# A change to a kernel

A Trainium2 kernel in Tile. Each change is traced through the code before it is run; then its result is given, and at the end why.

## The inputs

From the reference program:

~~~python
D_MODEL = 1024
BATCH = 1
SEQ = 2048
DEPTH = 2
N_MEM = 256
N_MIXERS = 2
N_A = (DEPTH + 1) // 2
N_B = DEPTH // 2
MIX_WIDTH = D_MODEL
MEM_HEADS = 4
MEM_HEAD_DIM = MIX_WIDTH // 4 // MEM_HEADS
MEM_WIDTH = MEM_HEADS * MEM_HEAD_DIM
MIXER_WIDTH = MIX_WIDTH - MEM_WIDTH
GLA_HEADS = 4
GLA_DV = MIXER_WIDTH // GLA_HEADS
GLA_DK = GLA_DV // 2
GLA_HK = GLA_HEADS * GLA_DK
GLA_GATE_RANK = 16
GLA_GATE_TAU = 16.0
GLA_CHUNK = 64
GLA_IN = 2 * GLA_HK + MIXER_WIDTH + GLA_GATE_RANK + MEM_WIDTH + MIX_WIDTH
DIL_GROUPS = ((128, 1), (512, 4), (2048, 16))
DIL_HEADS = 6
DIL_HEAD_DIM = MIXER_WIDTH // DIL_HEADS
DIL_IN = len(DIL_GROUPS) * 3 * MIXER_WIDTH + MEM_WIDTH + MIX_WIDTH
ROPE_THETA = 500000.0
ROPE_DIM = DIL_HEAD_DIM // 4
NORM_EPS = 1e-6
kernel_name = "hybrid_gla_dilated_memxattn"
_drawn_inputs = setup_inputs
def setup_inputs(seed: int = 0) -> dict:
    key = jax.random.key(seed)
    ks = jax.random.split(key, 16)
    f32 = jnp.float32
    nrm = lambda k, shape, scale: jax.random.normal(k, shape, f32) * scale
    return {
        "x": nrm(ks[0], (BATCH, SEQ, D_MODEL), 1.0),
        "mem": nrm(ks[1], (BATCH, N_MEM, D_MODEL), 1.0),
        "mem_norm_w": 1.0 + nrm(ks[2], (D_MODEL,), 0.02),
        "norm_w": 1.0 + nrm(ks[3], (DEPTH, D_MODEL), 0.02),
        "w_memkv": nrm(ks[4], (DEPTH, D_MODEL, 2 * MEM_WIDTH), D_MODEL ** -0.5),
        "w_out": nrm(ks[5], (DEPTH, MIX_WIDTH, D_MODEL), MIX_WIDTH ** -0.5),
        "w_in_a": nrm(ks[6], (N_A, D_MODEL, GLA_IN), D_MODEL ** -0.5),
        "w_gate_up": nrm(ks[7], (N_A, GLA_GATE_RANK, GLA_HK), GLA_GATE_RANK ** -0.5),
        "b_gate": nrm(ks[8], (N_A, GLA_HK), 0.1),
        "gla_norm_w": 1.0 + nrm(ks[9], (N_A, GLA_DV), 0.02),
        "w_in_b": nrm(ks[10], (N_B, D_MODEL, DIL_IN), D_MODEL ** -0.5),
        "final_norm_w": 1.0 + nrm(ks[11], (D_MODEL,), 0.02),
    }
def setup_inputs(seed=0):
    import zlib
    import numpy as np
    out = dict(_drawn_inputs(seed))
    spreads = {}
    factors = {'mem_norm_w': 8.0,
     'norm_w': 3.057,
     'b_gate': 2.872,
     'gla_norm_w': 5.984,
     'final_norm_w': 2.829}
    for name, (base, spread) in spreads.items():
        noise = np.random.default_rng([zlib.crc32(name.encode()), seed]).standard_normal(out[name].shape)
        drawn = base * np.exp(spread * noise) if base else spread * noise
        out[name] = __import__('jax').numpy.asarray(drawn.astype(out[name].dtype))
    for name, factor in factors.items():
        out[name] = (out[name] * factor).astype(out[name].dtype)
    return out
~~~

## The kernel

This version passes the check below. Parts that the changes do not touch are left out, as marked.

~~~python
import math
from contextlib import ExitStack
import concourse.bass as bass
import concourse.tile as tile
from concourse import mybir
F32 = mybir.dt.float32
F32R = mybir.dt.float32r
F16 = mybir.dt.float16
BF16 = mybir.dt.bfloat16
I32 = mybir.dt.int32
AF = mybir.ActivationFunctionType
ALU = mybir.AluOpType
AX = mybir.AxisListType
P = 128
T = 2048
D = 1024
KT = 8
NB = 16
EPS = 1e-6
HA = 4
DK = 96
DV = 192
NMEM = 256
# ... lines 24 to 28 left out
MANUAL = ("PE", "DVE", "Activation", "Pool")
SUMS_AT = (6, 8, 10, 12, 13, 14)
SWAP = [(i + 16) % 32 for i in range(32)]
def trunk(ctx, tc, a, out):
    nc = tc.nc
    PE, V, A, G, SY = nc.tensor, nc.vector, nc.scalar, nc.gpsimd, nc.sync
    uid = [0]
    def tl(pool, shape, dt, tag):
        uid[0] += 1
        return pool.tile(shape, dt, name=f"{tag}_{uid[0]}", tag=tag)
    def pool(name, bufs=1, side="left", space=None):
        kw = {"space": space} if space is not None else {"side": side}
        return tc.tile_pool(name=name, bufs=bufs, **kw)
    PS = bass.MemoryType.PSUM
    ps_mm = ctx.enter_context(pool("ps_mm", 2, space=PS))
    ps_tr = ctx.enter_context(pool("ps_tr", 2, space=PS))
    ps_g = ctx.enter_context(pool("ps_g", 2, space=PS))
    ps_o = ctx.enter_context(pool("ps_o", 1, space=PS))
    ps_x = ctx.enter_context(pool("ps_x", 1, space=PS))
    dram = ctx.enter_context(pool("dram", 1, space=bass.MemoryType.DRAM))
    cp = ctx.enter_context(pool("const", 1))
    sp = ctx.enter_context(pool("small", 4))
    stg = ctx.enter_context(pool("stg", 1))
    def bank(p_):
        return tl(p_, [P, 512], F32, p_.name)
# ... lines 54 to 58 left out
    ident = cload("ident", [P, P])
# ... lines 60 to 65 left out
    def col(n=1):
        ncol[0] += n
        return cols[:, ncol[0] - n:ncol[0]]
    eps = col()
    G.memset(eps, EPS)
    tiny = col()
    G.memset(tiny, 2.0 ** -40)
    lscale = col()
# ... lines 74 to 76 left out
    def bcast_row(ap, n):
        return bass.AP(tensor=ap.tensor, offset=ap.offset, ap=[[0, P], [1, n]])
    def pow2(dst_s, dst_inv, src, lo, target):
        e = tl(sp, [P, 1], F32, "p2e")
        V.tensor_scalar(out=e, in0=src, scalar1=lo, scalar2=None, op0=ALU.max)
        V.tensor_scalar(out=e.bitcast(I32), in0=e.bitcast(I32), scalar1=0x7F800000,
                        scalar2=None, op0=ALU.bitwise_and)
        V.tensor_scalar(out=dst_inv, in0=e, scalar1=1.0 / target, scalar2=None, op0=ALU.mult)
        V.reciprocal(dst_s, dst_inv)
    def colsum(src):
        t = bank(ps_tr)
        PE.matmul(t[:, 0:1], ones, src, start=True, stop=True)
        return t[:, 0:1]
    def norm_scale(raw, junk, cps, dve_sq=False):
        rm = tl(sp, [P, 2], F32, "rm")
        for i in range(2):
            hv = raw[:, 4 * i:4 * i + 4, :]
            if dve_sq and i == 1:
                V.tensor_tensor_reduce(out=junk[i], in0=hv, in1=hv, scale=1.0, scalar=0.0, op0=ALU.mult,
                                       op1=ALU.add, accum_out=rm[:, i:i + 1])
            else:
                A.activation(out=junk[i], in_=hv, func=AF.Square, accum_out=rm[:, i:i + 1])
        rb = tl(sp, [P, 1], BF16, "rb")
        V.tensor_tensor(out=rb, in0=rm[:, 0:1], in1=rm[:, 1:2], op=ALU.add)
        tot = bank(cps)[:, 0:1]
        PE.matmul(tot, ones, rb, start=True, stop=True)
        s = tl(sp, [P, 1], F32, "ws")
        A.activation(out=s, in_=tot, func=AF.Ln, bias=tiny)
        A.activation(out=s, in_=s, func=AF.Exp, scale=-0.5, bias=lscale)
        V.tensor_scalar(out=s.bitcast(I32), in0=s.bitcast(I32), scalar1=0x7F800000, scalar2=None,
                        op0=ALU.bitwise_and)
        inv = col()
        V.reciprocal(inv, s)
        return s, inv
    def load_w(wt, srcs, n, invh, staging, tag, cps, dve_sq=False):
        raw = tl(staging, [P, KT, n], F32, tag)
        for c0, ap in srcs:
            m = ap.shape[1]
            v = ap.rearrange("(k p) n -> p k n", p=P)
            for k0 in (0, 4):
                SY.dma_start(raw[:, k0:k0 + 4, c0:c0 + m], v[:, k0:k0 + 4, :])
        s, inv = norm_scale(raw, [wt[:, 1, 4 * i:4 * i + 4, :].bitcast(BF16) for i in range(2)], cps, dve_sq)
        for i in range(2):
            ks = slice(4 * i, 4 * i + 4)
            A.activation(out=wt[:, 0, ks], in_=raw[:, ks], func=AF.Copy, scale=s)
            V.scalar_tensor_tensor(out=wt[:, 1, ks], in0=raw[:, ks], scalar=s, in1=wt[:, 0, ks],
                                   op0=ALU.mult, op1=ALU.subtract)
        if invh is not None:
            V.tensor_tensor(out=inv, in0=inv, in1=invh, op=ALU.mult)
        return inv
    def load_w256(ap, invh, wpool, spool=None, cps=None):
        wt = tl(wpool, [P, 2, KT, 256], F16, "w")
        return wt, load_w(wt, [(0, ap)], 256, invh, spool or stg, "stg", cps or ps_tr)
    def rstd_of(ss, n, dim):
        t = tl(sp, [P, n], F32, f"rs{n}")
# ... lines 132 to 139 stand in the diff
    def split_T(src, n, emit):
        for k0 in range(0, n, 4):
            k1 = min(k0 + 4, n)
            t = bank(ps_tr)
            for k in range(k0, k1):
                PE.transpose(t[:, (k - k0) * P:(k - k0 + 1) * P], src[:, k * P:(k + 1) * P], ident)
            emit(k0, k1, t[:, :(k1 - k0) * P])
    def split_P(src, n, hl, pt):
        fl = hl.rearrange("p a n -> p (a n)")
        hi, lo = fl[:, :n], fl[:, n:2 * n]
        A.activation(out=hi, in_=src, func=AF.Copy)
        G.tensor_tensor(out=lo, in0=src, in1=hi, op=ALU.subtract)
        SY.dma_start_transpose(pt[:, :2 * n // P, :], fl[:, :2 * n])
        pf = pt.rearrange("p a n -> p (a n)")
        return pf[:, :n], pf[:, n:2 * n]
    def mm3(o, sh, sl, mh, ml, first, last):
        PE.matmul(o, sh, mh, start=first, stop=False)
        PE.matmul(o, sh, ml, start=False, stop=False)
        PE.matmul(o, sl, mh, start=False, stop=last)
    def proj(o, hT, wt, c0, n):
        for k in range(KT):
            mm3(o, hT[:, 0, k, :], hT[:, 1, k, :], wt[:, 0, k, c0:c0 + n], wt[:, 1, k, c0:c0 + n],
                k == 0, k == KT - 1)
    def mem_kv(i, memT, spools):
        wk = tl(spools[0], [P, KT, 256], F32, "stg")
        SY.dma_start(wk, a["w_memkv"][i, :, 0:256].rearrange("(k p) n -> p k n", p=P))
        wv = tl(spools[1], [P, KT, 256], F32, "stg")
        SY.dma_start(wv, a["w_memkv"][i, :, 256:512].rearrange("(k p) n -> p k n", p=P))
        kv = tl(wp, [P, 4, 512], F16, "w")
        invs = []
        for j, w in ((0, wk), (1, wv)):
            t = bank(ps_mm)
            for m in range(2):
                for k in range(KT):
                    ms = slice(m * P, (m + 1) * P)
                    PE.matmul(t[:, m * 256:(m + 1) * 256], w[:, k, ms] if j == 0 else memT[:, k, ms],
                              memT[:, k, :] if j == 0 else w[:, k, :], start=k == 0, stop=k == KT - 1)
            rm = tl(sp, [P, 1], BF16, "rb")
            V.tensor_reduce(out=rm, in_=t, axis=AX.X, op=ALU.max, apply_absolute_value=True)
            tot = colsum(rm)
            s = tl(sp, [P, 1], F32, "ws")
            inv = col()
            pow2(s, inv, tot, 2.0 ** -40, 2.0 ** 13)
            invs.append(inv)
            A.activation(out=kv[:, 2 * j, :], in_=t, func=AF.Copy, scale=s)
            V.scalar_tensor_tensor(out=kv[:, 2 * j + 1, :], in0=t, scalar=s, in1=kv[:, 2 * j, :],
                                   op0=ALU.mult, op1=ALU.subtract)
        SY.dma_start(kv_d[i].rearrange("j p n -> p j n"), kv)
        return invs
    def load_mem(i, pl, invs, iq, flip=False):
# ... lines 190 to 199 left out
        V.tensor_scalar(out=sc, in0=iq, scalar1=invs[0], scalar2=0.125 / SQ, op0=ALU.mult, op1=ALU.mult)
# ... lines 201 to 206 left out
        A.activation(out=q2[:, :, 0, :], in_=tv, func=AF.Copy, scale=SQ)
        V.scalar_tensor_tensor(out=q2[:, :, 1, :], in0=tv, scalar=SQ, in1=q2[:, :, 0, :], op0=ALU.mult,
                               op1=ALU.subtract)
# ... lines 210 to 217 left out
    def mem_scores(mem, qmT, wk, tg, hls):
# ... lines 219 to 222 left out
        for hh in range(2):
# ... lines 224 to 237 left out
            hl = tl(hls[hh][0], [P, 2, 512], F16, hls[hh][1]) if isinstance(hls[hh], tuple) else hls[hh]
# ... lines 239 to 257 left out
        V.tensor_scalar(out=den, in0=den, scalar1=ov, scalar2=None, op0=ALU.mult)
        A.activation(out=om, in_=o[:, 256:512], func=AF.Copy)
        V.tensor_tensor(out=om, in0=o[:, 0:256], in1=om, op=ALU.add)
        omv = om.rearrange("p (h d) -> p h d", h=4)
        V.tensor_tensor(out=omv, in0=omv, in1=den.unsqueeze(2).to_broadcast([P, 4, 64]), op=ALU.mult)
    def silu(ps, n, inv, neg, dst, wk, etag="e"):
        e = tl(wk, [P, 512], F32, etag)
        for c0 in range(0, n, 512 if len(inv) == 1 else 256):
# ... lines 266 to 269 left out
        A.activation(out=e[:, :n], in_=e[:, :n], func=AF.Exp)
        A.activation(out=e[:, :n], in_=e[:, :n], func=AF.Ln, bias=one1)
        A.activation(out=e[:, :n], in_=e[:, :n], func=AF.Exp, scale=-1.0)
        for c0 in range(0, n, 512 if len(inv) == 1 else 256):
# ... lines 274 to 279 left out
        V.tensor_scalar(out=t, in0=inv, scalar1=-1.0, scalar2=None, op0=ALU.mult)
        return t
    x, w_in_a, w_in_b = a["x"], a["w_in_a"], a["w_in_b"]
    hT_d = [tl(dram, [P, 2, KT, P], F16, f"hTd{b}") for b in range(NB)]
    og_d = [tl(dram, [P, 768], F32, f"ogd{b}") for b in range(NB)]
# ... lines 285 to 288 left out
    kv_d = tl(dram, [2, 4, P, 512], F16, "kvd")
    a21_d = tl(dram, [P, 2, 4, T // 2], F16, "a21d")
    s_d = {n: tl(dram, [P, 8, 2, 4, P], F16, n + "d") for n in ("S1", "S2", "S3", "S4")}
    v_d = {(hp, g, i): tl(dram, [P, 4, 2, 4, P], F16, f"vd{hp}_{g}_{i}") for hp in range(3) for g in range(3)
           for i in range(2)}
    sg_d = {h: tl(dram, [P, T], F32, f"sgd{h}") for h in range(8)}
    qm_d = [tl(dram, [P, 4, 512], F16, f"qmd{c}") for c in range(4)]
    br_d = [tl(dram, [P, 4, KT, P], F32, f"brd{c}") for c in range(4)]
    pa_ctx = ctx.enter_context(ExitStack())
    wp = pa_ctx.enter_context(pool("wpa", 5))
    ca = pa_ctx.enter_context(pool("ca", 1))
    sga = pa_ctx.enter_context(pool("sga", 1))
    cn = pa_ctx.enter_context(pool("cn", 1))
    def norm_w_scaled(i, p_, apply=True):
        nwb = tl(p_, [P, D], F32, f"nwb{i}")
        SY.dma_start(nwb, bcast_row(a["norm_w"][i], D))
        m = tl(sp, [P, 1], F32, "rm")
        V.tensor_reduce(out=m, in_=nwb, axis=AX.X, op=ALU.max, apply_absolute_value=True)
        s = tl(sp, [P, 1], F32, "ws")
        inv = col()
        pow2(s, inv, m, 2.0 ** -20, 2.0 ** 9)
        if not apply:
            s0 = col()
            V.tensor_copy(s0, s)
            return nwb, inv, s0
        V.tensor_scalar(out=nwb, in0=nwb, scalar1=s, scalar2=None, op0=ALU.mult)
        return nwb, inv
    with ExitStack() as c1:
        k1 = c1.enter_context(pool("k1", 2, "right"))
        k2 = c1.enter_context(pool("k2", 1, "right"))
        k0 = c1.enter_context(pool("k0", 1, "right"))
        w1 = c1.enter_context(pool("w1", 1, "right"))
        s1 = c1.enter_context(pool("s1", 1, "right"))
        def load_x(b):
            xt = tl(k1, [P, D], F32, "x")
            SY.dma_start(xt, x[b * P:(b + 1) * P, :])
            return xt
        def lw1(c0, n, spool, tag="stg"):
            wt = tl(w1, [P, 2, KT, n], F16, f"w1_{c0}")
            return wt, load_w(wt, [(0, w_in_a[:, c0:c0 + n])], n, invh0, spool, tag, ps_x, c0 != 1280)
        xts = {0: load_x(0)}
        nw0, invh0, sh0 = norm_w_scaled(0, k0, False)
        def ga(b):
# ... lines 332 to 338 stand in the diff
                hi = hT[:, 0, k0:k1_, :].rearrange("p k n -> p (k n)")
                A.activation(out=hi, in_=t, func=AF.Copy, scale=sh0)
                V.scalar_tensor_tensor(out=hT[:, 1, k0:k1_, :].rearrange("p k n -> p (k n)"), in0=t,
                                       scalar=sh0, in1=hi, op0=ALU.mult, op1=ALU.subtract)
# ... lines 343 to 352 stand in the diff
        wqk, iqk = lw1(256, 256, wp, "w")
        wq0, iq0 = lw1(0, 256, wp, "w")
        iqs = col(2)
        for j, i_ in ((0, iq0), (1, iqk)):
            V.tensor_scalar(out=iqs[:, j:j + 1], in0=i_, scalar1=DK ** -0.5, scalar2=None, op0=ALU.mult)
        wraw = tl(k0, [96, 384], F32, "wraw")
        G.memset(wraw, 0.0)
        for r0 in (0, 32, 64):
            SY.dma_start(wraw[r0:r0 + 16, :], a["w_gate_up"])
            if r0 != 32:
                SY.dma_start(wraw[r0 + 16:r0 + 17, :], a["b_gate"])
        gnw = tl(k2, [P, DV], F32, "gnw")
        SY.dma_start(gnw, bcast_row(a["gla_norm_w"][0], DV))
        bmix = col()
        V.tensor_reduce(out=bmix, in_=gnw, axis=AX.X, op=ALU.max, apply_absolute_value=True)
        wgu = tl(k0, [96, 384], F32R, "wgu")
        A.activation(out=wgu, in_=wraw, func=AF.Copy)
        V.tensor_tensor(out=wgu[64:96, :], in0=wraw[64:96, :], in1=wgu[64:96, :].bitcast(F32),
                        op=ALU.subtract)
        gls = []
        for i in range(2):
            t = tl(k0, [P, 96], F32R, f"gl{i}")
            G.memset(t.bitcast(F32), 0.0)
            G.memset(t[:, 16:17].bitcast(F32), 1.0)
            G.memset(t[:, 80:81].bitcast(F32), 1.0)
            gls.append(t)
        tr2 = tl(k0, [P, 2, P], F32, "tr2")
        SY.dma_start(tr2[:, 0], a["tri"])
        SY.dma_start(tr2[:, 1], a["rev"])
        tr3 = tl(k0, [P, 2, P], F32R, "tr3")
        V.tensor_copy(tr3, tr2)
        tri, rev = tr3[:, 0], tr3[:, 1]
        ind = tl(k0, [P, 2], F32, "ind")
        SY.dma_start(ind, a["ind"])
        cmask = tl(k2, [P, P], I32, "cmask")
        SY.dma_start(cmask, a["cmask"])
        ATs = []
        for i in range(2):
            t = tl(k2, [P, 512], F32, f"AT{i}")
            G.memset(t, 0.0)
# ... lines 393 to 494 stand in the diff
                PE.matmul(o, qs[:, h * P:(h + 1) * P], S[:, h, :], start=False, stop=True)
            Sn = tl(k1, [DK, HA, DV], F32, "S")
            for hp in range(2):
                t = bank(ps_g)
                for h in (2 * hp, 2 * hp + 1):
                    PE.matmul(t[:DK, (h % 2) * DV:(h % 2 + 1) * DV], elb[:, h * DK:(h + 1) * DK],
                              v[:, h * DV:(h + 1) * DV], start=True, stop=True)
# ... lines 502 to 560 stand in the diff
    with ExitStack() as c2:
        wo_p = c2.enter_context(pool("wo", 1, "right"))
        k1 = c2.enter_context(pool("a2k1", 2, "right"))
        k2 = c2.enter_context(pool("a2k2", 1, "right"))
        nw1, invh1 = norm_w_scaled(1, cn)
        wqm, iqm = w2[0]
        gneg = [neg_of(i) for _, i in w2[1:]]
        mem0 = load_mem(0, ca, kvi[0], iqm)
        V.tensor_scalar(out=bmix, in0=bmix, scalar1=14.0, scalar2=None, op0=ALU.mult)
        bv = tl(sp, [P, 1], F32, "rm")
        V.tensor_scalar(out=bv, in0=kvi[0][1], scalar1=2.0 ** 14, scalar2=None, op0=ALU.mult)
        V.tensor_tensor(out=bmix, in0=bv, in1=bmix, op=ALU.max)
        mhs = ((stg, "stg"), (sga, "stg"))
        def a2_q(b):
            hT = tl(k1, [P, 2, KT, P], F16, "hT")
            SY.dma_start(hT, hT_d[b])
            pq = bank(ps_mm)
            proj(pq[:, :256], hT, wqm, 0, 256)
            qm = split_qm(pq[:, :256], k2)
            om = tl(k1, [P, 256], F32, "om")
            mem_pv(mem0, mem_scores(mem0, mem_T(qm, k2), k2, ("mp", "mpt"), mhs), om, ps_g)
            return hT, om
        def a2_gate(hT):
            sg = tl(k1, [P, D], F32, "sg")
            for gh in range(2):
                pg = bank(ps_mm)
                for j in range(2):
                    proj(pg[:, j * 256:(j + 1) * 256], hT, w2[1 + gh * 2 + j][0], 0, 256)
                silu(pg, 512, [w2[1 + gh * 2 + j][1] for j in range(2)],
                     gneg[gh * 2:gh * 2 + 2], sg[:, gh * 512:(gh + 1) * 512], k2)
            gm = tl(sp, [P, 1], F32, "gm")
            V.tensor_reduce(out=gm, in_=sg, axis=AX.X, op=ALU.max, apply_absolute_value=True)
            V.tensor_tensor(out=gm, in0=gm, in1=bmix, op=ALU.mult)
            st = tl(sp, [P, 1], F32, "stok")
            it = tl(sp, [P, 1], F32, "itok")
            pow2(st, it, gm, 2.0 ** -40, 2.0 ** 14)
            return sg, st, it
        def a2_branch(b, om, sg, st):
            og = tl(k2, [P, 768], F32, "og")
            SY.dma_start(og, og_d[b])
            V.scalar_tensor_tensor(out=sg[:, 0:768], in0=og, scalar=st, in1=sg[:, 0:768], op0=ALU.mult,
# ... lines 602 to 605 left out
            def emit(k0, k1_, t):
                hi = bT[:, 0, k0:k1_, :].rearrange("p k n -> p (k n)")
                A.activation(out=hi, in_=t, func=AF.Copy)
                V.tensor_tensor(out=bT[:, 1, k0:k1_, :].rearrange("p k n -> p (k n)"), in0=t, in1=hi,
                                op=ALU.subtract)
            split_T(sg, KT, emit)
            return bT
        def a2_out(b, bT, it):
            cj = tl(sp, [P, 4], F32, "cj")
            V.tensor_scalar(out=cj, in0=iwo, scalar1=it, scalar2=None, op0=ALU.mult)
            xt = tl(k1, [P, D], F32, "x")
# ... lines 617 to 627 left out
        def a2_h2(b, xt):
# ... lines 629 to 631 left out
            if 0 < b < NB - 2:
                hl = as_[:, 2:4].rearrange("p a b n -> p (a b n)")
# ... lines 634 to 638 left out
            def emit(k0, k1_, t):
                tv = t.rearrange("p (k n) -> p k n", n=P)
                hi = h2T[:, 0, k0:k1_, b * P:(b + 1) * P]
                A.activation(out=hi, in_=tv, func=AF.Copy)
                V.tensor_tensor(out=h2T[:, 1, k0:k1_, b * P:(b + 1) * P], in0=tv, in1=hi, op=ALU.subtract)
# ... lines 644 to 675 left out
        hT, om = a2_q(0)
        for j in range(4):
            wt = tl(wo_p, [P, 2, KT, 256], F16, f"wo{j}")
# ... lines 679 to 687 left out
        xt = None
        for b in range(NB):
            bT = a2_branch(b, om, gt[0], gt[1])
            it = gt[2]
            if b + 1 < NB:
                hT, om = a2_q(b + 1)
# ... lines 694 to 699 left out
            xt = xo
# ... lines 701 to 717 left out
    wp = c3.enter_context(pool("wpb", 6))
# ... lines 719 to 731 left out
    def pair_sq(d):
        d["w"] = [tl(wp, [P, 2, KT, P], F16, "w") for _ in range(d["m"])]
        d["rm"] = tl(sp, [P, 2], F32, "rm")
        for j in range(d["m"]):
            A.activation(out=d["w"][j][:, 1].bitcast(BF16), in_=d["raw"][:, :, j * P:(j + 1) * P], func=AF.Square,
                         accum_out=d["rm"][:, j:j + 1])
    def pair_sum(d, cps, common=False):
        n = d["n"] = 1 if common else d["m"]
        rb = tl(sp, [P, n], BF16, f"rb{n}")
        if common:
            V.tensor_tensor(out=rb, in0=d["rm"][:, 0:1], in1=d["rm"][:, 1:2], op=ALU.add)
        else:
            V.tensor_copy(rb, d["rm"][:, 0:n])
        tot = bank(cps)[:, 0:n]
        PE.matmul(tot, ones, rb, start=True, stop=True)
        d["sc"] = tl(sp, [P, n], F32, f"ws{n}")
        A.activation(out=d["sc"], in_=tot, func=AF.Ln, bias=tiny)
        A.activation(out=d["sc"], in_=d["sc"], func=AF.Exp, scale=-0.5, bias=lscale)
    def pair_scale(d):
        n, m, s = d["n"], d["m"], d["sc"]
        V.tensor_scalar(out=s.bitcast(I32), in0=s.bitcast(I32), scalar1=0x7F800000, scalar2=None,
                        op0=ALU.bitwise_and)
        inv = col(n)
        V.reciprocal(inv, s)
        V.tensor_scalar(out=inv, in0=inv, scalar1=invh1, scalar2=None, op0=ALU.mult)
# ... lines 757 to 763 left out
        A.activation(out=d["w"][j][:, 0], in_=d["raw"][:, :, j * P:(j + 1) * P], func=AF.Copy, scale=d["s"][j])
    def pair_lo(d, j):
        w = d["w"][j]
        V.scalar_tensor_tensor(out=w[:, 1], in0=d["raw"][:, :, j * P:(j + 1) * P], scalar=d["s"][j], in1=w[:, 0],
                               op0=ALU.mult, op1=ALU.subtract)
# ... lines 769 to 777 left out
    heads = [((h // 2, g), h % 2) for h in range(6) for g in (2, 1, 0)]
# ... lines 779 to 784 left out
    with ExitStack() as cv:
        cv.enter_context(tc.manual_schedule(engines={mybir.EngineType.PE}))
# ... lines 787 to 796 left out
        def quad(i, k, hl, x, n=1):
# ... lines 798 to 825 left out
        COMBOS = ("B11", "T2", "T1", "T3", "B21", "T4", "B22")
        def set_raw(c0):
            raw = tl(stg, [P, KT, 256], F32, "stg")
# ... lines 829 to 837 left out
            V.tensor_tensor(out=d["inv"], in0=d["inv"], in1=invh1, op=ALU.mult)
# ... lines 839 to 958 left out
            V.scalar_tensor_tensor(out=sg, in0=t, scalar=wg4["inv"][0], in1=e, op0=ALU.mult, op1=ALU.mult)
# ... lines 960 to 999 left out
        after = None
        for n, (kind, key, c0) in enumerate(sets):
            if kind == "v":
                fsc[key] = col()
                V.tensor_scalar(out=fsc[key], in0=cur["inv"], scalar1=1.0 / SQ, scalar2=None, op0=ALU.mult)
# ... lines 1005 to 1049 left out
    c4.enter_context(tc.manual_schedule(engines={mybir.EngineType.PE}))
# ... lines 1051 to 1071 left out
        A.activation(out=X[r0:r0 + 32, :], in_=t[0:32, :], func=AF.Copy)
        hi = gdst(dst[:, 0, :], g, c)
        A.activation(out=hi, in_=perm(t, g), func=AF.Copy, scale=SQ)
        V.scalar_tensor_tensor(out=gdst(dst[:, 1, :], g, c), in0=perm(t, g), scalar=SQ, in1=hi, op0=ALU.mult,
                               op1=ALU.subtract)
# ... lines 1077 to 1081 left out
        V.tensor_tensor(out=X, in0=X, in1=rope[0][:, cs], op=ALU.mult)
        return W
    def rope_b(g, X, W):
        V.tensor_tensor(out=W, in0=X, in1=W, op=ALU.add)
        A.activation(out=fold(X.bitcast(F16)[:, 0:512], g), in_=perm(W, g), func=AF.Copy, scale=SQ)
    def rope_c(c, g, dsts, X, W):
        hl = X.bitcast(F16).rearrange("p (a n) -> p a n", a=2)
        hi, lo = fold(hl[:, 0], g), fold(hl[:, 1], g)
        V.scalar_tensor_tensor(out=lo, in0=perm(W, g), scalar=SQ, in1=hi, op0=ALU.mult, op1=ALU.subtract)
# ... lines 1091 to 1109 left out
        ws = []
        at = 0
        slots = []
# ... lines 1113 to 1121 left out
        at = 0
# ... lines 1123 to 1127 left out
        V.tensor_scalar(out=st[:, jc:jc + 2], in0=mx, scalar1=nsc, scalar2=LSP, op0=ALU.mult, op1=ALU.add)
        if mid:
            mid()
        at = 0
# ... lines 1132 to 1153 left out
        ob = hd["ob"]
# ... lines 1155 to 1194 left out
        nm = tl(gk, [16, 3, P], F32, "nm")[:, :, 0:n]
# ... lines 1196 to 1200 left out
        h, c, n, nm, dn = d
        mn = tl(gk, [16, P], F32, "mn")[:, 0:n]
        V.tensor_tensor(out=mn, in0=nm[:, 0, :], in1=nm[:, 1, :], op=ALU.min)
        V.tensor_tensor(out=mn, in0=mn, in1=nm[:, 2, :], op=ALU.min)
        for g in range(3):
            V.tensor_tensor(out=nm[:, g, :], in0=mn, in1=nm[:, g, :], op=ALU.subtract)
        A.activation(out=nm, in_=nm, func=AF.Exp)
        return h, c, n, nm, dn, mn
    def prep_out(h, c, n, nm, dn, mn):
        V.tensor_tensor(out=dn, in0=dn, in1=nm, op=ALU.mult)
        V.tensor_tensor(out=mn, in0=dn[:, 0, :], in1=dn[:, 1, :], op=ALU.add)
        V.tensor_tensor(out=mn, in0=mn, in1=dn[:, 2, :], op=ALU.add)
# ... lines 1213 to 1226 left out
        og = tl(gk, [P, 3, 512], F32, "og")
# ... lines 1228 to 1239 left out
        h, c, sg, og = it
# ... lines 1241 to 1243 left out
        V.tensor_tensor(out=fb[:, 0], in0=o0.rearrange("p (l q) -> p q l", q=16),
                        in1=fb[:, 0], op=ALU.mult)
# ... lines 1246 to 1249 left out
        h, c, sg, og = it
        acc = fb[:, 0]
        f1v = fb[:, 1].rearrange("p (r f) l -> p r f l", f=4)
        V.tensor_tensor(out=acc, in0=acc, in1=fb[:, 2], op=ALU.add)
        V.tensor_tensor(out=acc, in0=acc, in1=fb[:, 1], op=ALU.add)
        sv = sg.rearrange("p (l q) -> p q l", q=16)
        V.tensor_tensor(out=sv, in0=acc, in1=sv, op=ALU.mult)
# ... lines 1257 to 1261 left out
    hds, live = {}, {}
# ... lines 1263 to 1265 left out
        V.tensor_scalar(out=e, in0=t, scalar1=gneg5, scalar2=87.0, op0=ALU.mult, op1=ALU.min)
        A.activation(out=e, in_=e, func=AF.Exp)
        A.activation(out=e, in_=e, func=AF.Ln, bias=one1)
        A.activation(out=e, in_=e, func=AF.Exp, scale=-1.0)
# ... lines 1270 to 1272 left out
        V.scalar_tensor_tensor(out=sg, in0=t, scalar=wg5["inv"][0], in1=e, op0=ALU.mult, op1=ALU.mult)
# ... lines 1274 to 1437 left out
    def load_x(p_):
        fs.setdefault(p_, dict(p=p_, t={})).update(x=xts[p_ % 4], ss=tl(sp, [P, 4], F32, "ss4"), n=0, e=tl(pk, [P, D], BF16, "pm"))
        SY.dma_start(fs[p_]["x"], x1v[p_])
# ... lines 1441 to 1643 left out
~~~

## The check

Each version is built for the chip and then run in the instruction-level simulator with its race detector on. The run must end, and the outputs must be finite and agree with the reference within bounds. A version can fail by a data race, a semaphore race, a deadlock, NaN or inf, wrong values, a read of memory that it has not written, or a refusal by the build. The simulator fills memory that was never written with NaN and refuses most reads of bytes that still belong to an earlier tile. Tile gives a tile its slot at its first write; tiles of one tag take their slots in the order in which the code first writes them, while other ready work may be reordered; a deadlock over slots is found when the kernel is built. The race detector takes semaphore waits and drains, with what follows from them, as order. Queue order serves between TensorE's matmuls and transposes, except in the row-tile case below; on another engine it does not order a compute instruction's write after an earlier compute instruction's read, whatever the distance. It also counts as data races, when nothing orders them, two engines on one PSUM bank and 32-partition quadrant, reads included; two matmuls from different row tiles of one tiling mode into one bank and quadrant; and two Pool instructions in which different Q7 cores both read or both write the same 16 partitions, the cores being counted from each operand's start partition. A wait on an engine's compute instruction covers its earlier compute instructions. Most reads of SBUF or PSUM bytes last written under another tensor's name are refused, padding included.

## Change 1, to the kernel above

~~~diff
--- before.py
+++ after.py
@@ -132,8 +132,8 @@
         A.activation(out=t, in_=ss, func=AF.Ln, scale=1.0 / dim, bias=eps)
         A.activation(out=t, in_=t, func=AF.Exp, scale=-0.5)
         return t
-    def rowss(x, junkp):
-        j = tl(junkp, [P, D], BF16, "e")
+    def rowss(x, junkp, tag="e"):
+        j = tl(junkp, [P, D], BF16, tag)
         ss = tl(sp, [P, 1], F32, "ss")
         A.activation(out=j, in_=x, func=AF.Square, accum_out=ss)
         return ss
@@ -332,7 +332,10 @@
             xt = xts.pop(b)
             if b > 0 and b + 1 < NB:
                 xts[b + 1] = load_x(b + 1)
-            r = rstd_of(rowss(xt, k2), 1, D)
+            hl = tl(k2, [P, 2, D], F16, "hl")
+            ss = tl(sp, [P, 1], F32, "ss")
+            A.activation(out=hl[:, 1].bitcast(BF16), in_=xt, func=AF.Square, accum_out=ss)
+            r = rstd_of(ss, 1, D)
             V.scalar_tensor_tensor(out=xt, in0=xt, scalar=r, in1=nw0, op0=ALU.mult, op1=ALU.mult)
             hT = tl(k1, [P, 2, KT, P], F16, "hT")
             def emit(k0, k1_, t):
@@ -343,10 +346,28 @@
             split_T(xt, KT, emit)
             SY.dma_start(hT_d[b], hT)
             return hT
+        def ga_steps(b):
+            xt = xts.pop(b)
+            if b + 1 < NB:
+                xts[b + 1] = load_x(b + 1)
+            hl = tl(k2, [P, 2, D], F16, "hl")
+            ss = tl(sp, [P, 1], F32, "ss")
+            A.activation(out=hl[:, 1].bitcast(BF16), in_=xt, func=AF.Square, accum_out=ss)
+            yield
+            r = rstd_of(ss, 1, D)
+            V.scalar_tensor_tensor(out=xt, in0=xt, scalar=r, in1=nw0, op0=ALU.mult, op1=ALU.mult)
+            yield
+            A.activation(out=hl[:, 0], in_=xt, func=AF.Copy, scale=sh0)
+            yield
+            V.scalar_tensor_tensor(out=hl[:, 1], in0=xt, scalar=sh0, in1=hl[:, 0], op0=ALU.mult, op1=ALU.subtract)
+            hT = tl(k1, [P, 2, KT, P], F16, "hT")
+            SY.dma_start_transpose(hT.rearrange("p a k n -> p (a k) n"), hl.rearrange("p a n -> p (a n)"))
+            SY.dma_start(hT_d[b], hT)
+            hTs[b] = hT
         wv2, iv2 = lw1(1280, 272, s1)
-        hs = [ga(0)]
+        hTs = {0: ga(0)}
         xts[1] = load_x(1)
-        hs.append(ga(1))
+        hTs[1] = ga(1)
         wv0, iv0 = lw1(768, 256, stg)
         wv1, iv1 = lw1(1024, 256, sga)
         wk1, ik1 = lw1(512, 256, wp, "w")
@@ -393,102 +414,103 @@
             ATs.append(t)
         S = tl(k1, [DK, HA, DV], F32, "S")
         G.memset(S, 0.0)
-        def pre_a(b, hT):
-            v = tl(k1, [P, 768], F32, "v")
+        def pre_gl(d):
+            v = d["v"] = tl(k1, [P, 768], F32, "v")
             p0 = bank(ps_mm)
-            proj(p0[:, :272], hT, wv2, 0, 272)
-            gl = gls[b % 2]
+            proj(p0[:, :272], d["hT"], wv2, 0, 272)
+            gl = d["gl"] = gls[d["b"] % 2]
             A.activation(out=gl[:, 0:16], in_=p0[:, 256:272], func=AF.Copy, scale=iv2)
             V.scalar_tensor_tensor(out=gl[:, 32:48], in0=p0[:, 256:272], scalar=iv2,
                                    in1=gl[:, 0:16].bitcast(F32), op0=ALU.mult, op1=ALU.subtract)
             V.tensor_copy(gl[:, 64:80], gl[:, 0:16].bitcast(F32))
             A.activation(out=v[:, 512:768], in_=p0[:, :256], func=AF.Copy, scale=iv2)
+        def pre_glT(d):
             t = bank(ps_tr)
-            PE.transpose(t[:96, :P], gl.bitcast(F32), ident)
-            glT = tl(k2, [96, P], F32R, "glT")
+            PE.transpose(t[:96, :P], d["gl"].bitcast(F32), ident)
+            glT = d["glT"] = tl(k2, [96, P], F32R, "glT")
             V.tensor_copy(glT, t[:96, :P])
+        def pre_v(d, j):
+            if j == 0:
+                d["p1"] = bank(ps_mm)
+            o = d["p1"][:, j * 256:(j + 1) * 256]
+            proj(o, d["hT"], (wv0, wv1)[j], 0, 256)
+            A.activation(out=d["v"][:, j * 256:(j + 1) * 256], in_=o, func=AF.Copy, scale=(iv0, iv1)[j])
+        def pre_z(d):
             z = bank(ps_g)
-            PE.matmul(z[:, :384], glT, wgu, start=True, stop=True)
-            la = tl(k2, [P, 384], F32, "la")
+            PE.matmul(z[:, :384], d["glT"], wgu, start=True, stop=True)
+            la = d["la"] = tl(k2, [P, 384], F32, "la")
             A.activation(out=la, in_=z[:, :384], func=AF.Abs)
             A.activation(out=la, in_=la, func=AF.Exp, scale=-1.0)
             A.activation(out=la, in_=la, func=AF.Ln, bias=one1)
             V.scalar_tensor_tensor(out=la, in0=z[:, :384], scalar=0.0, in1=la, op0=ALU.min,
                                    op1=ALU.subtract)
+        def pre_la(d):
+            d["lah"] = tl(k2, [P, 384], F32R, "lah")
+            d["lal"] = tl(k2, [P, 384], F32R, "lal")
+            A.activation(out=d["lah"], in_=d["la"], func=AF.Copy)
+            V.tensor_tensor(out=d["lal"], in0=d["la"], in1=d["lah"].bitcast(F32), op=ALU.subtract)
+        def pre_eb(d):
             bb = bank(ps_g)
-            lah = tl(k2, [P, 384], F32R, "lah")
-            lal = tl(k2, [P, 384], F32R, "lal")
-            A.activation(out=lah, in_=la, func=AF.Copy)
-            V.tensor_tensor(out=lal, in0=la, in1=lah.bitcast(F32), op=ALU.subtract)
-            PE.matmul(bb[:, :384], tri, lah, start=True, stop=False)
-            PE.matmul(bb[:, :384], tri, lal, start=False, stop=True)
-            eb = tl(k1, [P, 384], F32, "eb")
-            enb = tl(k1, [P, 384], F32, "enb")
-            elb = tl(k1, [P, 384], F32, "elb")
-            A.activation(out=enb, in_=bb[:, :384], func=AF.Exp, scale=-1.0)
-            A.activation(out=eb, in_=bb[:, :384], func=AF.Exp)
+            PE.matmul(bb[:, :384], tri, d["lah"], start=True, stop=False)
+            PE.matmul(bb[:, :384], tri, d["lal"], start=False, stop=True)
+            for nm, sg_ in (("enb", -1.0), ("eb", 1.0)):
+                d[nm] = tl(k1, [P, 384], F32, nm)
+                A.activation(out=d[nm], in_=bb[:, :384], func=AF.Exp, scale=sg_)
+        def pre_elb(d):
             br = bank(ps_g)
-            PE.matmul(br[:, :384], rev, lah, start=True, stop=False)
-            PE.matmul(br[:, :384], rev, lal, start=False, stop=True)
+            PE.matmul(br[:, :384], rev, d["lah"], start=True, stop=False)
+            PE.matmul(br[:, :384], rev, d["lal"], start=False, stop=True)
             for h in range(HA):
-                PE.matmul(br[:DK, 384 + 2 * h:386 + 2 * h], la[:, h * DK:(h + 1) * DK], ind, start=True, stop=True)
-            A.activation(out=elb, in_=br[:, :384], func=AF.Exp)
-            dec = tl(k1, [DK, 8], F32, "dec")
-            A.activation(out=dec, in_=br[:DK, 384:392], func=AF.Exp)
-            return hT, (v, eb, enb, elb, dec)
-        def pre_b(hT, r):
-            v = r[0]
-            p1 = bank(ps_mm)
-            proj(p1[:, 0:256], hT, wv0, 0, 256)
-            A.activation(out=v[:, 0:256], in_=p1[:, 0:256], func=AF.Copy, scale=iv0)
-            proj(p1[:, 256:512], hT, wv1, 0, 256)
-            A.activation(out=v[:, 256:512], in_=p1[:, 256:512], func=AF.Copy, scale=iv1)
+                PE.matmul(br[:DK, 384 + 2 * h:386 + 2 * h], d["la"][:, h * DK:(h + 1) * DK], ind, start=True,
+                          stop=True)
+            d["elb"] = tl(k1, [P, 384], F32, "elb")
+            d["dec"] = tl(k1, [DK, 8], F32, "dec")
+            A.activation(out=d["elb"], in_=br[:, :384], func=AF.Exp)
+            A.activation(out=d["dec"], in_=br[:DK, 384:392], func=AF.Exp)
         def scaled(dst, ps, inv):
             V.scalar_tensor_tensor(out=dst, in0=ps, scalar=inv, in1=dst, op0=ALU.mult, op1=ALU.mult)
-        def pre_c(hT, r):
-            v, eb, enb, elb, dec = r
-            p2 = bank(ps_mm)
-            proj(p2[:, 0:256], hT, wk1, 0, 256)
-            scaled(enb[:, 128:384], p2[:, 0:256], ik1)
-            scaled(elb[:, 128:384], p2[:, 0:256], ik1)
-        def pre_d(hT, r):
-            v, eb, enb, elb, dec = r
-            p3 = bank(ps_mm)
-            proj(p3[:, 256:512], hT, wqk, 0, 256)
-            scaled(enb[:, 0:128], p3[:, 384:512], iqk)
-            scaled(elb[:, 0:128], p3[:, 384:512], iqk)
-            scaled(eb[:, 256:384], p3[:, 256:384], iqs[:, 1:2])
-            proj(p3[:, 0:256], hT, wq0, 0, 256)
-            scaled(eb[:, 0:256], p3[:, 0:256], iqs[:, 0:1])
-        def gla1(b, r):
-            v, eb, enb, elb, dec = r
-            dv = dec.rearrange("p (h c) -> p h c", c=2)
-            d0 = dv[:, :, 0:1].to_broadcast([DK, HA, P])
-            def heads(t):
-                return t.rearrange("p (h n) -> p h n", h=HA)
+        def pre_k(d):
+            d["p2"] = bank(ps_mm)
+            proj(d["p2"][:, 0:256], d["hT"], wk1, 0, 256)
+        def pre_k_out(d, nm):
+            scaled(d[nm][:, 128:384], d["p2"][:, 0:256], ik1)
+        def pre_qk(d):
+            d["p3"] = bank(ps_mm)
+            proj(d["p3"][:, 256:512], d["hT"], wqk, 0, 256)
+        def pre_qk_out(d):
+            p3 = d["p3"]
+            scaled(d["enb"][:, 0:128], p3[:, 384:512], iqk)
+            scaled(d["eb"][:, 256:384], p3[:, 256:384], iqs[:, 1:2])
+            scaled(d["elb"][:, 0:128], p3[:, 384:512], iqk)
+        def pre_q(d):
+            proj(d["p3"][:, 0:256], d["hT"], wq0, 0, 256)
+            scaled(d["eb"][:, 0:256], d["p3"][:, 0:256], iqs[:, 0:1])
+        def heads(t):
+            return t.rearrange("p (h n) -> p h n", h=HA)
+        def gla_T(d):
+            d0 = d["dec"].rearrange("p (h c) -> p h c", c=2)[:, :, 0:1].to_broadcast([DK, HA, P])
             t = bank(ps_tr)
             for h in range(HA):
-                PE.transpose(t[:DK, h * P:(h + 1) * P], enb[:, h * DK:(h + 1) * DK], ident)
-            kT = tl(k1, [DK, 512], F32, "kT")
+                PE.transpose(t[:DK, h * P:(h + 1) * P], d["enb"][:, h * DK:(h + 1) * DK], ident)
+            kT = d["kT"] = tl(k1, [DK, 512], F32, "kT")
             A.activation(out=kT, in_=t[:DK, :], func=AF.Copy)
             t = bank(ps_tr)
             for h in range(HA):
-                PE.transpose(t[:DK, h * P:(h + 1) * P], eb[:, h * DK:(h + 1) * DK], ident)
-            qT = tl(k1, [DK, 512], F32, "qT")
+                PE.transpose(t[:DK, h * P:(h + 1) * P], d["eb"][:, h * DK:(h + 1) * DK], ident)
+            qT = d["qT"] = tl(k1, [DK, 512], F32, "qT")
             A.activation(out=qT, in_=t[:DK, :], func=AF.Copy)
-            qs = tl(k1, [DK, 512], F32, "qs")
+            qs = d["qs"] = tl(k1, [DK, 512], F32, "qs")
             V.tensor_tensor(out=heads(qs), in0=heads(t[:DK, :]), in1=d0, op=ALU.mult)
+        def gla_A(d):
             am = bank(ps_g)
             for h in range(HA):
                 hs_ = slice(h * P, (h + 1) * P)
-                PE.matmul(am[:, hs_], kT[:, hs_], qT[:, hs_], start=True, stop=True)
-            AT = ATs[b % 2]
+                PE.matmul(am[:, hs_], d["kT"][:, hs_], d["qT"][:, hs_], start=True, stop=True)
+            AT = d["AT"] = ATs[d["b"] % 2]
             V.copy_predicated(heads(AT), cmask.unsqueeze(1).to_broadcast([P, HA, P]), heads(am))
-            return AT, qs
-        def gla2(b, r, aq, S):
-            v, eb, enb, elb, dec = r
-            AT, qs = aq
-            ob = [bank(ps_o), bank(ps_x)]
+        def gla_o(d, S):
+            v, elb, dec, AT, qs = (d[k] for k in ("v", "elb", "dec", "AT", "qs"))
+            ob = d["ob"] = [bank(ps_o), bank(ps_x)]
             for h in range(HA):
                 o = ob[h // 2][:, (h % 2) * DV:(h % 2 + 1) * DV]
                 PE.matmul(o, AT[:, h * P:(h + 1) * P], v[:, h * DV:(h + 1) * DV], start=True, stop=False)
@@ -502,59 +524,192 @@
                 for h in (2 * hp, 2 * hp + 1):
                     V.scalar_tensor_tensor(out=Sn[:, h, :], in0=S[:, h, :], scalar=dec[:, 2 * h + 1:2 * h + 2],
                                            in1=t[:DK, (h % 2) * DV:(h % 2 + 1) * DV], op0=ALU.mult, op1=ALU.add)
-            ss = tl(sp, [P, 4], F32, "ss4")
+            d["ss"] = tl(sp, [P, 4], F32, "ss4")
             oj = tl(k2, [P, DV], BF16, "oj")
             for h in range(HA):
                 A.activation(out=oj, in_=ob[h // 2][:, (h % 2) * DV:(h % 2 + 1) * DV], func=AF.Square,
-                             accum_out=ss[:, h:h + 1])
-            r4 = rstd_of(ss, 4, DV)
+                             accum_out=d["ss"][:, h:h + 1])
+            return Sn
+        def gla_out(d):
+            r4 = rstd_of(d["ss"], 4, DV)
             og = tl(k1, [P, 768], F32, "og")
             for h in range(HA):
                 V.scalar_tensor_tensor(out=og[:, h * DV:(h + 1) * DV],
-                                       in0=ob[h // 2][:, (h % 2) * DV:(h % 2 + 1) * DV],
+                                       in0=d["ob"][h // 2][:, (h % 2) * DV:(h % 2 + 1) * DV],
                                        scalar=r4[:, h:h + 1], in1=gnw, op0=ALU.mult, op1=ALU.mult)
-            SY.dma_start(og_d[b], og)
-            return Sn
-        pres = {}
+            SY.dma_start(og_d[d["b"]], og)
+        def mem_rows():
+            mnw = tl(wp, [P, D], F32, "w")
+            SY.dma_start(mnw, bcast_row(a["mem_norm_w"], D))
+            mts = tl(sga, [P, 2, D], F32, "stg")
+            for m in range(2):
+                SY.dma_start(mts[:, m, :], a["mem"][m * P:(m + 1) * P, :])
+            yield
+            for m in range(2):
+                mt = mts[:, m, :]
+                r = rstd_of(rowss(mt, k2, "hl"), 1, D)
+                yield
+                V.scalar_tensor_tensor(out=mt, in0=mt, scalar=r, in1=mnw, op0=ALU.mult, op1=ALU.mult)
+                yield
+                for k0_ in (0, 4):
+                    t = bank(ps_tr)
+                    for k in range(k0_, k0_ + 4):
+                        PE.transpose(t[:, (k - k0_) * P:(k - k0_ + 1) * P], mt[:, k * P:(k + 1) * P], ident)
+                    V.tensor_copy(memT[:, k0_:k0_ + 4, m * P:(m + 1) * P], t.rearrange("p (k n) -> p k n", n=P))
+                    yield
+        def mem_load(i):
+            ws_ = []
+            for j, sp_ in enumerate((stg, sga)):
+                w = tl(sp_, [P, KT, 256], F32, "stg")
+                SY.dma_start(w, a["w_memkv"][i, :, j * 256:(j + 1) * 256].rearrange("(k p) n -> p k n", p=P))
+                ws_.append(w)
+            return ws_
+        def mem_steps(i, ws_, kv):
+            invs = kvi[i]
+            for j, w in enumerate(ws_):
+                t = bank(ps_mm)
+                for m in range(2):
+                    for k in range(KT):
+                        ms = slice(m * P, (m + 1) * P)
+                        PE.matmul(t[:, m * 256:(m + 1) * 256], w[:, k, ms] if j == 0 else memT[:, k, ms],
+                                  memT[:, k, :] if j == 0 else w[:, k, :], start=k == 0, stop=k == KT - 1)
+                rm = tl(sp, [P, 1], BF16, "rb")
+                V.tensor_reduce(out=rm, in_=t, axis=AX.X, op=ALU.max, apply_absolute_value=True)
+                yield
+                tot = colsum(rm)
+                s = tl(sp, [P, 1], F32, "ws")
+                inv = col()
+                pow2(s, inv, tot, 2.0 ** -40, 2.0 ** 13)
+                invs.append(inv)
+                A.activation(out=kv[:, 2 * j, :], in_=t, func=AF.Copy, scale=s)
+                V.scalar_tensor_tensor(out=kv[:, 2 * j + 1, :], in0=t, scalar=s, in1=kv[:, 2 * j, :],
+                                       op0=ALU.mult, op1=ALU.subtract)
+                yield
+            SY.dma_start(kv_d[i].rearrange("j p n -> p j n"), kv)
+        def w2_steps(x):
+            c0 = 1552 if x == 0 else 1808 + (x - 1) * 256
+            raw = tl((stg, sga)[x % 2], [P, KT, 256], F32, "stg")
+            v = w_in_a[:, c0:c0 + 256].rearrange("(k p) n -> p k n", p=P)
+            for k0_ in (0, 4):
+                SY.dma_start(raw[:, k0_:k0_ + 4, :], v[:, k0_:k0_ + 4, :])
+            wt = tl(wp, [P, 2, KT, 256], F16, "w")
+            for _ in range(6):
+                yield
+            rm = tl(sp, [P, 2], F32, "rm")
+            for i in range(2):
+                ks = slice(4 * i, 4 * i + 4)
+                A.activation(out=wt[:, 1, ks].bitcast(BF16), in_=raw[:, ks], func=AF.Square,
+                             accum_out=rm[:, i:i + 1])
+                yield
+            rb = tl(sp, [P, 1], BF16, "rb")
+            V.tensor_tensor(out=rb, in0=rm[:, 0:1], in1=rm[:, 1:2], op=ALU.add)
+            yield
+            tot = colsum(rb)
+            s = tl(sp, [P, 1], F32, "ws")
+            A.activation(out=s, in_=tot, func=AF.Ln, bias=tiny)
+            A.activation(out=s, in_=s, func=AF.Exp, scale=-0.5, bias=lscale)
+            V.tensor_scalar(out=s.bitcast(I32), in0=s.bitcast(I32), scalar1=0x7F800000, scalar2=None,
+                            op0=ALU.bitwise_and)
+            inv = col()
+            V.reciprocal(inv, s)
+            V.tensor_tensor(out=inv, in0=inv, in1=invh0, op=ALU.mult)
+            yield
+            for i in range(2):
+                ks = slice(4 * i, 4 * i + 4)
+                A.activation(out=wt[:, 0, ks], in_=raw[:, ks], func=AF.Copy, scale=s)
+                yield
+                V.scalar_tensor_tensor(out=wt[:, 1, ks], in0=raw[:, ks], scalar=s, in1=wt[:, 0, ks],
+                                       op0=ALU.mult, op1=ALU.subtract)
+            w2.append((wt, inv))
+        blk = [dict(b=b) for b in range(NB)]
+        def blk_hT(b):
+            blk[b]["hT"] = hTs.pop(b)
+            return blk[b]
         for b in range(2):
-            pres[b] = pre_a(b, hs[b])
-        for f in (pre_b, pre_c, pre_d):
-            for b in range(2):
-                f(*pres[b])
-        w2 = []
-        wo = []
-        aqs = {0: gla1(0, pres[0][1])}
+            pre_gl(blk_hT(b))
+            pre_glT(blk[b])
+            pre_z(blk[b])
+            pre_la(blk[b])
+            pre_eb(blk[b])
+            pre_elb(blk[b])
+        for b in range(2):
+            for j in range(2):
+                pre_v(blk[b], j)
+        for b in range(2):
+            pre_k(blk[b])
+            for nm in ("enb", "elb"):
+                pre_k_out(blk[b], nm)
+        for b in range(2):
+            pre_qk(blk[b])
+            pre_qk_out(blk[b])
+            pre_q(blk[b])
+        w2, wo = [], []
+        gla_T(blk[0])
+        gla_A(blk[0])
+        xts[2] = load_x(2)
+        for _ in ga_steps(2):
+            pass
+        memT = tl(s1, [P, KT, NMEM], F32, "stg")
+        kvi = [[], []]
+        act = []
+        def tick():
+            for g in list(act):
+                if next(g, 0) == 0:
+                    act.remove(g)
+        c1.enter_context(tc.manual_schedule(engines={getattr(mybir.EngineType, e_) for e_ in MANUAL}))
+        kvr = None
         for b in range(NB):
-            S = gla2(b, pres[b][1], aqs[b], S)
-            if b + 2 < NB:
-                hT = ga(b + 2)
-            if b + 2 < NB:
-                pres[b + 2] = pre_a(b + 2, hT)
-            if b + 2 < NB:
-                pre_b(*pres[b + 2])
-            if b + 2 < NB:
-                pre_c(*pres[b + 2])
-            if b + 2 < NB:
-                pre_d(*pres[b + 2])
-            if b + 1 < NB:
-                aqs[b + 1] = gla1(b + 1, pres[b + 1][1])
-            if b == 1:
-                memT = tl(s1, [P, KT, NMEM], F32, "stg")
-                mnw = tl(wp, [P, D], F32, "w")
-                SY.dma_start(mnw, bcast_row(a["mem_norm_w"], D))
-                mts = tl(sga, [P, 2, D], F32, "stg")
-                for m in range(2):
-                    mt = mts[:, m, :]
-                    SY.dma_start(mt, a["mem"][m * P:(m + 1) * P, :])
-                    r = rstd_of(rowss(mt, k2), 1, D)
-                    V.scalar_tensor_tensor(out=mt, in0=mt, scalar=r, in1=mnw, op0=ALU.mult, op1=ALU.mult)
-                    def emit(k0_, k1_, t, m=m):
-                        V.tensor_copy(memT[:, k0_:k1_, m * P:(m + 1) * P], t.rearrange("p (k n) -> p k n", n=P))
-                    split_T(mt, KT, emit)
-                kvi = [mem_kv(i, memT, (stg, sga)) for i in range(2)]
-            if 2 <= b < 7:
-                c0 = 1552 if b == 2 else 1808 + (b - 3) * 256
-                w2.append(load_w256(w_in_a[:, c0:c0 + 256], invh0, wp, stg if b % 2 else sga))
+            n = blk_hT(b + 2) if b + 2 < NB else None
+            m = blk[b + 1] if b + 1 < NB else None
+            if b + 3 < NB:
+                act.append(ga_steps(b + 3))
+            if b == 0:
+                act.append(mem_rows())
+            if b in (2, 11):
+                kvr = mem_load(b // 11)
+            if b == 3:
+                act.append(mem_steps(0, kvr, tl(wp, [P, 4, 512], F16, "w")))
+            if 5 <= b < 10:
+                act.append(w2_steps(b - 5))
+            if n:
+                pre_gl(n)
+            tick()
+            S = gla_o(blk[b], S)
+            if n:
+                pre_glT(n)
+            gla_out(blk[b])
+            if n:
+                pre_v(n, 0)
+            tick()
+            if n:
+                pre_z(n)
+                pre_v(n, 1)
+            tick()
+            if n:
+                pre_la(n)
+            if m:
+                gla_T(m)
+            if n:
+                pre_k(n)
+            else:
+                if b == NB - 2:
+                    act.append(mem_steps(1, kvr, tl(k1, [P, 4, 512], F16, "x")))
+            tick()
+            if m:
+                gla_A(m)
+            if n:
+                pre_eb(n)
+                pre_qk(n)
+                pre_k_out(n, "enb")
+            tick()
+            if n:
+                pre_elb(n)
+                pre_k_out(n, "elb")
+                pre_qk_out(n)
+                pre_q(n)
+            tick()
+        while act:
+            tick()
     ch = ctx.enter_context(ExitStack())
     h2p = ch.enter_context(pool("h2p", 1, "right"))
     h2T = tl(h2p, [P, 2, KT, T], F16, "h2T")
~~~

### Trace

1. The diff, in order.
 - `rowss` gains a `tag` argument, default "e".
 - `ga` takes a `k2` tile tagged "hl" ([P, 2, D] F16) and squares into half of it.
 - `ga_steps` is a new generator. It takes an "hl" tile and uses it across three yields, then runs a DMA transpose into `hT` (k1) and a store to `hT_d[b]`.
 - `hs` becomes the dict `hTs`.
 - `pre_a` to `pre_d` and `gla1`/`gla2` are cut into pieces that pass a dict `d`. They touch ps_mm, ps_g, ps_tr, ps_o and ps_x, and the tags v, eb, enb, elb, dec, kT, qT, qs, la, lah and lal.
 - `mem_rows`, `mem_load`, `mem_steps` and `w2_steps` are new. They touch "stg" in stg, sga and s1, "w" in wp, and "hl" in k2.
 - The main loop is rebuilt around `act` and `tick()`, under `manual_schedule` for PE, DVE, Activation and Pool.

2. Is `ga` legal? `A.activation(out=hl[:, 1].bitcast(BF16), in_=xt, func=AF.Square, accum_out=ss)` writes 1024 two-byte elements into SBUF, and `r` reads `ss` after that write. Nothing later reads the squared junk. The one "hl" slot comes free after that activation, so `ga(1)` follows `ga(0)` cleanly.

3. Is the new transpose well formed? `hl` flattened is [128, 2048] F16 and `hT` viewed as "p (a k) n" is [128, 16, 128]. Block index a*8+k matches hi/lo and k-tile. The dtype is two-byte, the destination is SBUF and the issuer is SY, which meets the Trainium skill's DMA page on crossbar transpose. Both halves are written first: `hl[:, 0]` by the Copy, and `hl[:, 1]` by the scalar_tensor_tensor, which overwrites the squares.

4. What do the ticks do? `next(g, 0) == 0` is false on a bare yield (None) and true at exhaustion, so a generator leaves the list on the call that ends it. Each iteration with `n` present calls `tick()` six times: after `pre_gl`, after `pre_v(n, 0)`, after `pre_v(n, 1)`, after `pre_k`, after `pre_qk`/`pre_k_out`, and after `pre_q`.

5. First trip, b = 0. `act.append(ga_steps(b + 3))` comes first and `act.append(mem_rows())` second, so act = [ga_steps(3), mem_rows].
 - Tick 1: ga_steps(3) takes `hl` and issues the ACT Square into `hl[:, 1]`. mem_rows only issues the loads of `mnw` and `mts`, then yields.
 - Tick 2: ga_steps(3) runs `rstd_of` and scales `xt`, then yields. mem_rows reaches `r = rstd_of(rowss(mt, k2, "hl"), 1, D)`, whose Square writes a new tile `j` tagged "hl".
 - Tick 3: ga_steps(3) issues `A.activation(out=hl[:, 0], in_=xt, func=AF.Copy, scale=sh0)`. mem_rows scales `mt`.
 - Tick 4: ga_steps(3) issues the DVE write of `hl[:, 1]`, then the transpose that reads all of `hl`.

6. Can `j` and `hl(3)` both hold a slot? `k2 = c1.enter_context(pool("k2", 1, "right"))` gives one buffer per tag. Both tiles come from this same `k2` object: `mem_rows` and `ga_steps` are closures in the same `with ExitStack() as c1` block, and `k2` is not rebound inside it. One slot serves the tag, sized to the larger tile.

7. When is that slot free for `j`? `hl(3)` was first written at tick 1, so it holds the slot. Its release depends on all its accessors, the tick 3 Copy, the tick 4 DVE write and the transpose among them. The first write of `j` is an ACT instruction emitted at tick 2, ahead of the tick 3 Copy, which is also on ACT.

8. Could the Copy pass the Square of `j`? Under free scheduling it could, since it does not depend on `j`. But `c1.enter_context(tc.manual_schedule(engines={getattr(mybir.EngineType, e_) for e_ in MANUAL}))` runs before the `for b` loop, and MANUAL lists "Activation". That keeps ACT in the written order. The Square of `j` then waits for the release of `hl(3)`, which waits for the Copy behind that Square on the same engine. The cycle closes within ACT. It needs no timing coincidence, since the tick sequence is fixed in Python.

9. Does the second memory row collide too? mem_rows spends tick 3 on scaling and ticks 4 and 5 on transposes, and reaches `rowss` for m = 1 at tick 6. ga_steps(3) has emitted its last `hl` access at tick 4, so there the accesses are in order. Only m = 0 interleaves badly, and one collision is enough.

10. ps_mm, two banks, middle trip b = 3 with mem_steps(0). At tick 1 p0 and the j = 0 bank are live; p1 takes p0's bank after p0's reads are written. At tick 2 the j = 0 reads finish. At tick 3 the j = 1 bank takes that slot, with p1 already fully read. p2 follows p1, and p3 comes after the tick 4 reads. No cycle forms here.

11. stg/sga and w2_steps. Each generator has 12 yields and ends on its 13th call. w2_steps(0) starts at b = 5 tick 1 and ends at b = 7 tick 1. It stands ahead of w2_steps(2) in the list, so its last reads of stg are written before the next generator's compute. mem_rows ends at b = 1 tick 4, before `mem_load(0)` takes sga at b = 2. This pairing closes.

12. Other k1 rotations, two buffers. The tile `enb(b+2)` is written after `gla_T(b+1)`, and `elb(b)` is last read in `gla_o(b)`, before `pre_elb(b+2)`. The tile `hT(b+3)` is written at tick 4 of trip b, when `hT(b+1)` was finished in the previous trip. At the tail, `mem_steps(1, ...)` takes an "x" tile of 4096 bytes, the same size as [P, D] F32, after the last `xt` is consumed. No second fault is found.

13. Space: "hl" needs 4 KiB per partition where k2 had a 2 KiB "e" junk tile. The growth is small, and the total cannot be formed with lines left out.

14. Weighing: the "hl" cycle at b = 0, tick 2 is certain given written order on ACT, and is met when slots are assigned at build. No data race or wrong value is reached before it. The forecast is a deadlock over the single "hl" slot of `k2`, between the Square in `mem_rows` and the later Copy in `ga_steps(3)`. The remaining doubt is whether manual scheduling holds ACT strictly to the written order.

Verdict before the run: it deadlocks (chance of passing: 5 in 100).

### Result

The version deadlocked.

~~~text
DeadlockException: Deadlock detected!
Tile stg_437_2351 (needed by I-2352, InstDMACopy from kernel.py::594) is waiting for a slot of tag 'stg' of pool 'stg' (bufs=1); all of that tag's slots are held by stg_308_1454.
Tile stg_309_1456 (needed by I-1457, InstDMACopy from kernel.py::564) is waiting for a slot of tag 'stg' of pool 'sga' (bufs=1); all of that tag's slots are held by stg_228_916.
Tile x_271_1206 (needed by I-1207, InstDMACopy from kernel.py::324) is waiting for a slot of tag 'x' of pool 'k1' (bufs=2); all of that tag's slots are held by x_216_862, x_224_909.
Tile hl_242_989 (needed by I-991, InstActivation from kernel.py::138) is waiting for a slot of tag 'hl' of pool 'k2' (bufs=1); all of that tag's slots are held by hl_225_911.
If the tiles on a line above must be live at the same time, raise bufs= for their tag or give some of them another tag.
  line 1795, in kernel: with tile.TileContext(nc, schedule_with_timeline_sim=True) as tc, ExitStack() as ctx:
~~~

## Trying a fix

Steps 5 to 8 found this fault: `hl_242` is the junk tile of `rowss`, `hl_225` the tile of `ga_steps(3)`. The waits of `x_271`, `stg_309` and `stg_437` follow. Squares parked in the unfilled part of `memT` need no "hl" slot and no added space.

~~~diff
--- before.py
+++ after.py
@@ -548,5 +548,8 @@
             for m in range(2):
                 mt = mts[:, m, :]
-                r = rstd_of(rowss(mt, k2, "hl"), 1, D)
+                ss = tl(sp, [P, 1], F32, "ss")
+                A.activation(out=memT[:, :, m * P:(m + 1) * P], in_=mt.rearrange("p (k n) -> p k n", n=P),
+                             func=AF.Square, accum_out=ss)
+                r = rstd_of(ss, 1, D)
                 yield
                 V.scalar_tensor_tensor(out=mt, in0=mt, scalar=r, in1=mnw, op0=ALU.mult, op1=ALU.mult)
~~~

Only `ga` and `ga_steps` now take "hl", one block after another, so Activation meets no wait on its own later work. Each half of `memT` receives squares first and is fully overwritten by the two copies before any matmul reads it. `memT` is first written two ticks earlier, after the last use of its slot by `wv2` staging. What remains is a hidden fault, such as `v(b+2)` against `gla_o(b)`, which looks acyclic, or the total space. Chance of passing: 80 in 100.

The patched version passed the check.

The run confirms the cause: the build orders all instructions, the outputs agree, and the "x" and "stg" waits were indeed consequences. The patched version was not run on a chip. The patch cures the fault for the check and keeps each overlap of the change; the squares of a row now only precede the copies into the same half of `memT`. The `tag` argument of `rowss` keeps no printed caller.

## Why change 1 failed

A tile takes its slot at its first write and frees it after its last access, and the check says that a deadlock over slots is found when the kernel is built. On an engine held to written order, a first write that waits for a slot must not stand ahead of an access that the release needs. Before the change, `rowss(xt, k2)` and `rowss(mt, k2)` used a junk tile with a single access, outside this manual schedule.

On a chip. The build stops while the instructions are being ordered, so no program exists and nothing reaches a chip.

The trace in hindsight. Steps 5 to 8 decided it, and they hold. Recounted: six ticks per full trip; `ga_steps(3)` ends at tick 4; `mem_rows` reaches its second Square at tick 6 and ends at b = 1 tick 4; `w2_steps` has 6 + 2 + 1 + 1 + 2 = 12 yields. Step 14's open doubt, whether ACT is held to the written order, is not settled by the message alone. On DVE, which MANUAL also lists, the write of `hl[:, 1]` stands behind the scaling of `mt`, which waits for the same Square, so a reorderable Copy alone would not have freed the slot. Step 13 could not total the space because lines are left out; the patched version builds with the same 4 KiB "hl" tile.

To carry over. When code is split into interleaved generators under a manual schedule, check for each tag, whatever its number of buffers, which slot a first write must wait for. No access that the release of that slot needs may stand behind that first write on an engine held to written order, or behind something that itself waits for it. A first write between another tile's accesses is not a fault in itself. `mem_load(1)` at b = 11 first-writes "stg" from SY, which MANUAL does not list, before the last read by `w2_steps(4)`, and the patched version passes.
